# A change to a kernel

A Trainium2 kernel in raw Bass. Each change is traced through the code before it is run; then its result is given, and at the end why.

## The inputs

From the reference program:

~~~python
D_MODEL = 1024
BATCH = 1
SEQ = 512
DEPTH = 2
HEAD_DIM = 64
MLA_HEADS = 8
MLA_NOPE = 64
MLA_ROPE = 32
MLA_V = 64
MLA_Q_LORA = 384
MLA_KV_LORA = 256
ROPE_THETA = 10000.0
SWA_HEADS = 8
SWA_KV_HEADS = 2
SWA_WINDOW = 128
REL_BUCKETS = 32
REL_MAX_DIST = 128
FOX_HEADS = 16
D_FF = 4 * D_MODEL
D_PLE = 256
BLOCK_Q = 128
DN_ALPHA = (2 * DEPTH) ** 0.25
DN_BETA = (8 * DEPTH) ** -0.25
NORM_EPS = 1e-5
NEG_INF = -1e30
N_EVEN = (DEPTH + 1) // 2
N_ODD = DEPTH // 2
EVEN_SPLIT = (MLA_Q_LORA, MLA_KV_LORA, MLA_ROPE, SWA_HEADS * HEAD_DIM,
              SWA_KV_HEADS * HEAD_DIM, SWA_KV_HEADS * HEAD_DIM)
EVEN_IN = MLA_Q_LORA + MLA_KV_LORA + MLA_ROPE + (SWA_HEADS + 2 * SWA_KV_HEADS) * HEAD_DIM
EVEN_MIX = MLA_HEADS * MLA_V + SWA_HEADS * HEAD_DIM
ODD_SPLIT = (FOX_HEADS * HEAD_DIM, FOX_HEADS * HEAD_DIM, FOX_HEADS * HEAD_DIM, FOX_HEADS)
ODD_IN = 3 * FOX_HEADS * HEAD_DIM + FOX_HEADS
ODD_MIX = FOX_HEADS * HEAD_DIM
DEPTH_2 = 1
CHUNK = 64
N_BRANCH = 4
def setup_inputs(seed=0):
    out = dict(first_inputs(seed))
    for name, value in second_inputs(seed + 1).items():
        if name != "x":
            out[name + "_2"] = value
    return out
def setup_inputs(seed=0):
    import zlib
    import numpy as np
    out = dict(_drawn_inputs(seed))
    spreads = {}
    factors = {'ev_q_norm': 8.0,
     'ev_kv_norm': 8.0,
     'ev_sinks': 59.196,
     'ple_b_gate': 5.858,
     'norm_mem_2': 4.621,
     'rel_bias': 3.662,
     'hgrn_norm_2': 4.006,
     'pool_scale_2': 2.9}
    for name, (base, spread) in spreads.items():
        noise = np.random.default_rng([zlib.crc32(name.encode()), seed]).standard_normal(out[name].shape)
        drawn = base * np.exp(spread * noise) if base else spread * noise
        out[name] = __import__('jax').numpy.asarray(drawn.astype(out[name].dtype))
    for name, factor in factors.items():
        out[name] = (out[name] * factor).astype(out[name].dtype)
    return out
~~~

## The kernel

This version passes the check below. Parts that the changes do not touch are left out, as marked.

~~~python
import math
from contextlib import ExitStack
import numpy as np
import concourse.bass as bass
from concourse import mybir
F32, F32R, BF16, I32 = mybir.dt.float32, mybir.dt.float32r, mybir.dt.bfloat16, mybir.dt.int32
ALU, ACT, AX = mybir.AluOpType, mybir.ActivationFunctionType, mybir.AxisListType
P = 128
T = 512
D = 1024
DT = D // P
TT = T // P
# ... lines 13 to 60 left out
        self.now[sem] = self.now.get(sem, 0) + 1
        assert (sem, key) not in self.found, (sem, key)
        self.found[sem, key] = self.now[sem]
    def value(self, sem, key):
        return self.known[sem, key] if self.known is not None else 1
# ... lines 66 to 72 stand in the diff
    cnt = Counts(known)
    ctx = ExitStack()
    with ctx:
        sem = {n: ctx.enter_context(nc.semaphore(n)) for n in SEMS}
# ... lines 77 to 81 left out
        PB = [ctx.enter_context(nc.psum_tensor(f"PB{i}", [P, T], F32)) for i in range(8)]
        base = nc.sbuf_base
        top = [(base + 63) // 64 * 64]
        def at(name, shape, dt, off):
            return nc.alloc_sbuf_tensor_at(name, shape, dt, offset=off)
        def sb(name, shape, dt):
            size = (int(np.prod(shape[1:])) * (2 if dt == BF16 else 4) + 31) // 32 * 32
            h = at(name, shape, dt, top[0])
# ... lines 90 to 96 left out
        XH = sb("XH", [P, DT, T], F32R)
        XL = sb("XL", [P, DT, T], F32R)
        acc_at = top[0]
        ACC = sb("ACC", [P, DT, T], F32)
# ... lines 101 to 103 left out
        ONES = sb("ONES", [P, P], F32)
        ONER = sb("ONER", [P, P], F32R)
# ... lines 106 to 112 left out
        arena = top[0]
        def region(name, shape, dt):
            return sb(name, shape, dt)
# ... lines 116 to 127 left out
        KR = at("KR", [96, T], F32, top[0] - 0)
# ... lines 129 to 133 left out
        V4 = at("V4", [P, TT, T], F32, latent_at)
        Q96 = at("Q96", [96, 8, T], F32, acc_at)
        BIAS = region("BIAS", [P, 8, 256], F32)
        end_a = top[0]
        BAND = at("BAND", [P, 8, 256], F32, end_a - 8192 - 16384)
        top[0] = arena
# ... lines 140 to 144 left out
        XIN = at("XIN", [P, TT, D], F32, acc_at)
# ... lines 146 to 150 left out
        OH = region("OH", [P, DT, T], F32R)
        OL = region("OL", [P, DT, T], F32R)
        end_c = top[0]
        top[0] = arena
# ... lines 155 to 160 stand in the diff
        assert max(end_a, end_b, end_c) <= nc.sbuf_usable_end, (end_a, end_b, end_c, nc.sbuf_usable_end)
        top[0] = mixer
        YH = region("YH", [P, 4, 2, T], F32R)
        YL = region("YL", [P, 4, 2, T], F32R)
# ... lines 165 to 178 left out
        MSK = at("MSK", [P, TT, T], BF16, mixer + 16384)
        end_d = top[0]
        HV = at("HV", [P, TT, NMEM], F32, zone)
        HG = at("HG", [P, 2, T], F32, zone + 4096)
        top[0] = zone2
        QQ = region("QQ", [P, 4, T], F32)
        FC = region("FC", [P, 4, T], F32)
        KK = region("KK", [P, 4, T], F32)
        LMASK = at("LMASK", [P, 8, P], F32, mixer + 16384)
        BONE = region("BONE", [P, P], F32)
        OFF = region("OFF", [P, 3, 4, 8], F32)
        end_e = top[0]
        EE = at("EE", [P, 4, T], F32, acc_at)
        XX = at("XX", [P, 4, T], F32, acc_at + 8192)
        ATT = at("ATT", [P, 4, 10, P], F32, arena)
        MIN = at("MIN", [P, 2, D], F32, acc_at)
        MT = at("MT", [P, DT, NMEM], F32, acc_at + 8192)
        MH = at("MH", [P, DT, NMEM], F32R, mixer)
        ML = at("ML", [P, DT, NMEM], F32R, mixer + 8192)
        SQM = at("SQM", [P, DT, NMEM], F32, arena)
        SQX = at("SQX", [P, DT, T], F32, arena)
        PZ = at("PZ", [P, 2, 528], F32, arena)
        PA = at("PA", [P, 2, 528], F32, arena + 4224)
        PBf = at("PBf", [P, 2, 528], F32, arena + 8448)
        PO = at("PO", [P, 2, T], F32, arena + 12672)
        CNT = at("CNT", [P, 2, T], F32, zone2)
        PW = at("PW", [P, 2, 64], F32, arena + 16768)
        OO = at("OO", [P, 2, T], F32, acc_at)
        OS = at("OS", [P, 2, T], F32, acc_at + 4096)
        H2 = at("H2", [P, 12, T], F32R, arena + 12288 + 8192)
        L2 = at("L2", [P, 12, T], F32R, arena + 12288 + 8192 + 24576)
        GT2 = at("GT2", [P, 2, T], F32, arena)
        HS2 = at("HS2", [P, 4, T], F32, arena + 4096)
# ... lines 212 to 233 left out
        def wait(eng, name, key):
            eng.wait_ge(sem[name], cnt.value(name, key))
        def done(ins, name, key):
            ins.then_inc(sem[name], 1)
            cnt.note(name, key)
# ... lines 239 to 245 left out
        def evac_of(eng, m):
            eng.wait_ge(evac[m % 2], m // 2 + 1)
        def hi_ahead(act, st, k=0, i=0, per=0):
# ... lines 249 to 254 left out
            act.activation(WH[:, s], RAW[:, s], ACT.Copy).then_inc(hi_done[s], 1)
        def lo_ahead(dve, st, k=0, i=0, per=0):
# ... lines 257 to 260 left out
            dve.tensor_tensor(WL[:, s], RAW[:, s], WH[:, s].bitcast(F32), ALU.subtract).then_inc(lo_done[s], 1)
# ... lines 262 to 366 left out
        def dve_max(dve, kind, h, qb):
# ... lines 368 to 375 left out
            if kind == "swa":
# ... lines 377 to 383 left out
                wait(dve, "chain_d", ("mx", n))
                done(dve.tensor_scalar(st[:, 1:2], st[:, 0:1], SINK[:, h:h + 1], -1.0, ALU.max, ALU.mult), "rowmax", n)
            else:
                done(dve.reduce_max(st[:, 0:1], PB[2 + n % 2][:, 0:w], AX.X), "chain_d", ("mx", n))
                wait(dve, "chain_d", ("mx", n))
# ... lines 389 to 404 left out
        def dve_normalise(dve, kind, h, qb):
# ... lines 406 to 408 left out
            if kind == "swa":
                wait(dve, "sinkexp", n)
                done(dve.tensor_tensor(st[:, 2:3], st[:, 2:3], st[:, 3:4], ALU.add), "chain_d", ("sum", n))
                wait(dve, "chain_d", ("sum", n))
            else:
                wait(dve, "score_free", n)
            done(dve.reciprocal(st[:, 0:1], st[:, 2:3]), "chain_d", ("rec", n))
            wait(dve, "chain_d", ("rec", n))
            done(dve.tensor_scalar(PR[:, n % 2, 0:w], PR[:, n % 2, 0:w], st[:, 0:1], None, ALU.mult), "probs_n", n)
        def act_copy_transposed(act, kind, h, qb):
# ... lines 419 to 424 left out
            done(act.activation(PT[:, h % 2, ks[0]:ks[0] + len(ks), qb * P:qb * P + P],
                                PB[4 + n % 2][:, 0:len(ks) * P].rearrange("p (j q) -> p j q", q=P), ACT.Copy), "ptev", n)
        def out_parts(kind):
# ... lines 428 to 430 left out
            return (OH, OL) if kind == "fox" else (XH, XL)
        def act_out(act, kind, pair, tile):
            g = HEAD0[kind] // 2 + pair
            wait(act, "pv", 2 * g + 1)
            done(act.activation(out_parts(kind)[0][:, tile], PB[6][:], ACT.Copy), "o_hi", g)
        def dve_out(dve, kind, pair, tile):
# ... lines 437 to 439 left out
            done(dve.tensor_tensor(ol[:, tile], PB[6][:], oh[:, tile].bitcast(F32), ALU.subtract), "o_lo", g)
# ... lines 441 to 451 left out
        def dve_attend(dve, kind, heads, tile0, between=nothing):
            items = [(h, qb) for h in heads for qb in range(TT)]
            dve_max(dve, kind, *items[0])
            for c, (h, qb) in enumerate(items):
                if c + 1 < len(items):
                    dve_max(dve, kind, *items[c + 1])
                dve_normalise(dve, kind, h, qb)
                if h % 2 == 0 and qb == 1 and c > 1:
                    dve_out(dve, kind, h // 2 - 1, tile0 + h // 2 - 1)
                between(c)
            dve_out(dve, kind, heads[-1] // 2, tile0 + heads[-1] // 2)
        SW = RS[:].rearrange("p (a n) -> p a n", a=2)
        def pe_misc(pe, k, fn):
            if misc_order[k] > 0:
                wait(pe, "misc_free", misc_keys[misc_order[k] - 1])
            done(fn(), "misc", k)
        def small_bank_free(eng, k):
# ... lines 469 to 480 stand in the diff
                x = pe.matmul(PB[7][:], ONES[:], X[:, j], start=j == 0, stop=j == DT - 1)
            done(x, "misc", ("var", key))
        def rsqrt_act(act, key, width, eps, n=T):
            wait(act, "misc", ("var", key))
# ... lines 485 to 487 left out
        def rsqrt_dve(dve, key, width, eps, n=T):
            wait(dve, "misc", ("var", key))
            wait(dve, "rs_exp", key)
            done(dve.tensor_scalar(TMP[:, 0:n], PB[7][:, 0:n], 1.0 / width, eps, ALU.mult, ALU.add), "misc_free", ("var", key))
            done(dve.tensor_tensor(VT[:, 0:n], RS[:, 0:n], RS[:, 0:n], ALU.mult), "chain_d", ("n1", key))
            wait(dve, "misc_free", ("var", key))
            wait(dve, "chain_d", ("n1", key))
            done(dve.scalar_tensor_tensor(VT[:, 0:n], VT[:, 0:n], -0.5, TMP[:, 0:n], ALU.mult, ALU.mult), "chain_d", ("n2", key))
            wait(dve, "chain_d", ("n2", key))
            done(dve.scalar_tensor_tensor(RS[:, 0:n], VT[:, 0:n], 1.5, RS[:, 0:n], ALU.add, ALU.mult), "rsq", key)
            wait(dve, "rsq", key)
        def ln_act(act, key, st):
# ... lines 500 to 507 stand in the diff
            for j in range(DT):
# ... lines 509 to 517 stand in the diff
                     *(("cen", (key, j)) if j < DT - 1 else ("misc_free", ("mean", key))))
            rsqrt_dve(dve, key, D, 1e-5)
            wait(dve, "rsq", key)
            for j in range(DT + 1):
                if j < DT:
                    done(dve.scalar_tensor_tensor(ACC[:, j], ACC[:, j], VEC[:, g + j:g + j + 1], RS[:], ALU.mult, ALU.mult), "norm", (key, j))
                    wait(dve, "norm", (key, j))
                    done(dve.tensor_scalar(X[:, j], ACC[:, j], VEC[:, b + j:b + j + 1], None, ALU.add), "ln_t", (key, j))
                if j > 0:
                    wait(dve, "x_hi", (key, j - 1))
                    done(dve.tensor_tensor(XL[:, j - 1], X[:, j - 1], XH[:, j - 1].bitcast(F32), ALU.subtract), "x_lo", (key, j - 1))
        misc_keys = ["vec", "vec2", ("var", "cq"), ("var", "ckv"), "kswap", "vs", "bandv",
                     *[("qswap", h) for h in range(8)], *[("bandt", k) for k in range(4)], *[("v4", j) for j in range(4)],
                     ("mean", "ln1_0"), ("var", "ln1_0"), ("mean", "ln2_0"), ("var", "ln2_0"),
                     *[("vp", j) for j in range(8)],
                     ("mean", "ln1_1"), ("var", "ln1_1"), ("mean", "ln2_1"), ("var", "ln2_1"),
                     ("var", "mem"), ("mv", 0), ("mv", 1), ("var", "mixpre"), ("pw", 0), ("pw", 1), "iwt", "svt",
                     ("hv", 0), ("hv", 1), ("var", "hg0"), ("var", "hg1"), ("var", "mixpost"), ("var", "ffnpre"),
                     ("var", "ffnpost")]
# ... lines 537 to 546 left out
        SLOT = (0, 4, 7, 9)
        M_MQ = 0
        M_OUT = DT + 12 + 16 + 8 + 48 + 2 + 16
        if LAYERS == 2:
            M_OUT += 1 + 24 + 8 + 48 + 2 + 16
        M_MQ = M_OUT + DT + 4
        if SECOND:
            M_OUT += DT + 4 + 24 + 64 + 8 + sum(2 * n + 8 for n in HID)
        def wview(name, l=0):
            return t[name][l].rearrange("(k p) n -> p k n", p=P)
        n_small = 16 * (3 + len(vec_src) + len(vec2_src))
        HP = 2
        block = ctx.enter_context(nc.Block())
        @block.sync
        def _(sp):
            st = Stream()
# ... lines 563 to 580 left out
            def second_loads():
# ... lines 582 to 584 left out
                wait(sp, "x_new", (1, DT - 1))
# ... lines 586 to 641 left out
            sp.dma_start(SINK, t["ev_sinks"][0:1, :].to_broadcast([P, 8])).then_inc(sem["small_in"], 16)
# ... lines 643 to 677 left out
            if LAYERS == 2:
                W = wview("od_w_in")
                loadn(W[:, :, 3072:3088], 8, 16)
                for j in range(8):
                    for c in range(3):
                        loadn(W[:, :, c * D + j * P:c * D + j * P + P], 8, P)
                    if j == 0:
                        wait(sp, "zeroed", "ones_q")
                        wait(sp, "fox_c", 1)
# ... lines 687 to 698 left out
            for g in range(2):
                for k in range(TT):
                    evac_of(sp, M_OUT + TT * g + k)
# ... lines 702 to 704 left out
        def _(pool):
            done(pool.memset(RAW[:], 0.0), "zeroed", "raw")
            done(pool.memset(VT[:, 0:2 * P], 0.0), "zeroed", "vrow")
            done(pool.memset(ONES[:], 1.0), "zeroed", "ones")
# ... lines 709 to 724 stand in the diff
                wait(pool, "rn", ("mixpre", DT - 1))
                done(pool.memset(PZ[:, :, 0:16], 0.0), "zeroed", "pz")
                done(pool.memset(TMP[:], 1.0), "zeroed", "tmp")
                wait(pool, "zeroed", "tmp")
                done(pool.memset(TMP[:].rearrange("p (c n) -> p c n", n=64)[:, :, 0:1], 0.0), "zeroed", "restart")
                st = Stream()
                st.n = N_RANK
                for c in range(12):
                    lo_ahead(pool, st)
                    st.n += 1
                wait(pool, "ptev", 159)
                wait(pool, "o_lo", 19)
                done(pool.memset(ATT[:], 0.0), "zeroed", "att")
        @block.tensor
        def _(pe):
            st = Stream()
            def turn(key, src, n_in):
                def go():
                    for k in range(n_in):
                        x = pe.transpose(PB[7][:, k * P:k * P + P], src[:, k * P:k * P + P], ID[:])
                    return x
                pe_misc(pe, key, go)
# ... lines 747 to 764 left out
            def squares(key, js):
                def go():
                    for j in js:
                        wait(pe, "sq", j)
                        x = pe.matmul(PB[7][:], ONES[:], PT[:, j // 4, j % 4], start=j == js[0], stop=j == js[-1])
                    return x
                pe_misc(pe, ("var", key), go)
            def sum_squares(key, src, n, width=T, ones=None):
                def go():
                    for j in range(n):
                        wait(pe, "sq2", (key, j))
                        x = pe.matmul(PB[7][:, 0:width], (ONES if ones is None else ones)[:], src[:, j], start=j == 0, stop=j == n - 1)
                    return x
                pe_misc(pe, ("var", key), go)
            def second_pe():
# ... lines 780 to 788 left out
                for c in range(4):
# ... lines 790 to 792 left out
                    if c >= 2:
                        evac_of(pe, st.m - 1)
                        turn(("mv", c - 2), VT, 2)
                sum_squares("mixpre", SQX, DT)
                lin1(8, XH, XL, before=lambda k: wait(pe, "r_lo", ("mixpre", k)))
                for c in range(7):
                    lin1(8, XH, XL)
                pe.wait_ge(sem["pw_in"], 48)
                for j in range(2):
# ... lines 802 to 807 left out
                    pe_misc(pe, ("pw", j), go)
                for key in ("iwt", "svt"):
                    lin1(8, XH, XL)
                    evac_of(pe, st.m - 1)
                    turn(key, VT, 4)
                lin1(8, XH, XL)
# ... lines 814 to 846 left out
                for lv in range(8):
                    wait(pe, "hg_x", (lv, 1)) if lv < 7 else wait(pe, "hg_small", "qk")
# ... lines 849 to 856 left out
                wait(pe, "hg_x", (7, 1))
# ... lines 858 to 864 left out
                wait(pe, "hg_x", (8, 1))
# ... lines 866 to 894 left out
                lin_loop([8], 8, XH, XL, first=lambda k: wait(pe, "r_lo", ("merged", k)))
                sum_squares("mixpost", SQX, DT)
                sum_squares("ffnpre", SQX, DT)
                for c, n in enumerate(HID):
                    hb = sum(HID[:c])
                    for o in range(2):
                        for e in range(2):
                            lin1(8, XH, XL, before=(lambda k: wait(pe, "r_lo", ("ffnpre", k))) if c == o == e == 0 else None)
# ... lines 903 to 951 left out
            wait(pe, "chain_p", "krope")
# ... lines 953 to 975 left out
            def mlp(l):
                for half in range(2):
# ... lines 978 to 983 left out
                    lin_loop([8, 8], 8, HH, HL, first=lambda k: pe.wait_ge(sem["h_lo"], hb + k + 1))
# ... lines 985 to 1023 left out
            for g in range(2):
                j = 4 * g + 3
                wait(pe, *(("hx", ("ffnpost", j)) if SECOND else ("x_new", (LAYERS - 1, j))))
# ... lines 1027 to 1034 left out
        def _(act):
# ... lines 1036 to 1073 left out
            for c in range(4):
                step()
                b, ub = st.bank(0)
                act.activation(QS[:, c], PB[b][:], ACT.Copy).then_inc(evac[b], 1)
# ... lines 1078 to 1081 left out
            act.activation(VT[:], PB[b][:], ACT.Copy).then_inc(evac[b], 1)
# ... lines 1083 to 1085 left out
            for h in range(8):
# ... lines 1087 to 1089 left out
                if h % 2 == 0:
                    wait(act, "misc", ("v4", h // 2 - 1) if h else "vs")
                act.activation(VT[h % 2 * 64:h % 2 * 64 + 64, :], PB[b][64:128], ACT.Copy).then_inc(evac[b], 1)
# ... lines 1093 to 1101 left out
            def mlp(l):
                for half in range(2):
# ... lines 1104 to 1109 left out
                    with act.Fori(0, 4) as i:
                        for k in range(4):
# ... lines 1112 to 1114 left out
                            act.wait_ge(sem["h_lo"], i * 4 + (HP + hb + k - 1))
                            act.activation(HS[:, k % 2], HR[:, k % 2], ACT.Square).then_inc(sem["h_sq"], 1)
                            act.wait_ge(sem["h_sq"], i * 4 + (hb + k + 1))
                            act.activation(HH[:, bass.ds(i * 4 + k, 1), :], HS[:, k % 2:k % 2 + 1], ACT.Copy).then_inc(sem["h_hi"], 1)
# ... lines 1119 to 1121 left out
            def ple(l):
# ... lines 1123 to 1130 left out
                if l < LAYERS - 1:
                    s, u = st.slot(-1)
                    act.wait_ge(used[s], u + 1)
                    for j in range(DT):
                        wait(act, "x_new", (l, j))
# ... lines 1136 to 1150 left out
            def second_act():
# ... lines 1152 to 1161 left out
                wait(act, "misc", ("mv", 0))
# ... lines 1163 to 1172 left out
                for j in range(2):
                    wait(act, "misc", ("pw", j))
# ... lines 1175 to 1177 left out
                wait(act, "misc", "iwt")
# ... lines 1179 to 1190 left out
                wait(act, "misc", "svt")
                copy_out(VT[:])
                wait(act, "misc", ("hv", 0))
# ... lines 1194 to 1197 left out
                wait(act, "hg_small", "lb0")
                done(act.activation(LBV[:, 1], LBV[:, 0], ACT.Exp), "hg_e", "lb")
                def hgrn_logs(c):
                    if c == 9:
                        wait(act, "hg_small", "split")
                        done(act.activation(ACC[:, 0:4], ACC[:, 0:4], ACT.Ln), "hg_e", "ln1")
                        done(act.activation(FC[:], FC[:], ACT.Ln), "hg_e", "ln2")
                    if c == 14:
                        wait(act, "hg_small", "scan")
                        done(act.activation(ACC[:, 0:4], ACC[:, 4:8], ACT.Tanh, scale=0.5), "hg_e", "tanh")
                act_attend(act, "dsa", range(4), 0, hgrn_logs)
                for lv in range(9):
                    wait(act, "hg_d", (lv, 1))
# ... lines 1211 to 1217 left out
                for pr in range(2):
                    rsqrt_act(act, f"hg{pr}", 64, EPS6)
                    wait(act, "hg_small", ("y", pr))
# ... lines 1221 to 1248 left out
                for c, n in enumerate(HID):
                    hb = sum(HID[:c])
                    def pairs(i, per=4):
                        for k in range(4):
# ... lines 1253 to 1259 left out
                            else:
                                b, ub = st.bank(k, i, 4)
                                act.wait_ge(evac[b], ub + 1)
                                act.activation(H2[:, bass.ds(i * 2 + o, 1), :], HS2[:, 2 + o:3 + o], ACT.Copy, scale=0.5).then_inc(sem["h_relu"], 1)
# ... lines 1264 to 1287 left out
            if LAYERS == 2:
                skip()
                wait(act, "fox_c", "neg")
                done(act.activation(FZ[:, 1], FZ[:, 1], ACT.Exp), "chain_a", "fe")
                wait(act, "chain_a", "fe")
                done(act.activation(FZ[:, 1], FZ[:, 1], ACT.Ln, bias=ONES[0:16, 0:1]), "chain_a", "fl")
                def project(j):
# ... lines 1295 to 1309 left out
                    if j:
                        wait(act, "misc", ("vp", j - 1))
                    act.activation(VT[:], PB[b][:], ACT.Copy).then_inc(evac[b], 1)
# ... lines 1313 to 1325 left out
            for g in range(2):
                for k in range(TT):
                    b, ub = st.bank(0)
                    if g == 0 or k % 2:
                        wait(act, "out_t", (k, g))
                        act.activation(OUTT[:, g, k], PB[b][:], ACT.Copy).then_inc(evac[b], 1)
                    st.m += 1
        @block.vector
        def _(dve):
# ... lines 1335 to 1358 left out
            wait(dve, "misc", "vec")
            done(dve.tensor_copy(VEC[:], PB[7][:, 0:P]), "misc_free", "vec")
            wait(dve, "misc", "vec2")
# ... lines 1362 to 1366 left out
            done(dve.tensor_scalar(HB[:, 8:16], VEC[:, g0:g0 + 8], 0.5, None, ALU.mult), "chain_d", "hb")
# ... lines 1368 to 1386 left out
            def rotate(dst, swap_key, out_name, out_key):
                wait(dve, "misc", swap_key)
# ... lines 1389 to 1392 left out
                done(dve.tensor_tensor(dst, dst, COS, ALU.mult), "chain_d", ("rc", swap_key))
                wait(dve, "misc_free", swap_key)
                wait(dve, "chain_d", ("rc", swap_key))
# ... lines 1396 to 1409 left out
            def token_major(key, dst):
                wait(dve, "misc", key)
                done(dve.tensor_copy(dst, PB[7][:].rearrange("p (j n) -> p j n", n=P)), "misc_free", key)
            token_major("vs", VS[:])
            wait(dve, "misc", "bandv")
# ... lines 1415 to 1423 left out
            for k in range(4):
                wait(dve, "misc", ("bandt", k))
# ... lines 1426 to 1450 left out
            def mlp(l):
                for half in range(2):
                    for j in range(2 * half):
                        b, ub = st.bank(0)
                        wait(dve, "pt_hi", (l, j))
                        dve.tensor_tensor(PTL[:, j], PB[b][:], PTH[:, j].bitcast(F32), ALU.subtract).then_inc(evac[b], 1)
                        st.m += 1
                    hb = (2 * l + half) * 16
                    with dve.Fori(0, 4) as i:
                        for k in range(4):
# ... lines 1461 to 1464 left out
                            dve.wait_ge(sem["h_hi"], i * 4 + (hb + k + 1))
                            dve.tensor_tensor(HL[:, bass.ds(i * 4 + k, 1), :], HS[:, k % 2:k % 2 + 1], HH[:, bass.ds(i * 4 + k, 1), :].bitcast(F32), ALU.subtract).then_inc(sem["h_lo"], 1)
# ... lines 1467 to 1469 left out
            def ple(l):
                for o in range(8):
# ... lines 1472 to 1477 left out
                    if o:
                        wait(dve, "x_new", (l, o - 1))
                    dve.scalar_tensor_tensor(GP[:, 0], GT[:, o % 2], 1.0, PB[b][:], ALU.add, ALU.mult).then_inc(evac[b], 1)
                    dve.wait_ge(evac[b], ub + 1)
                    done(dve.scalar_tensor_tensor(X[:, o], GP[:, 0], 0.5, X[:, o], ALU.mult, ALU.add), "x_new", (l, o))
# ... lines 1483 to 1487 left out
            def to_acc_loop(per_out, add):
# ... lines 1489 to 1506 left out
                for k in range(4):
                    s, u = st.slot(k + 3, i, 4)
                    if 4 * u + s < total_tiles:
                        dve.wait_ge(hi_done[s], u + 1)
                        dve.tensor_tensor(WL[:, s], RAW[:, s], WH[:, s].bitcast(F32), ALU.subtract).then_inc(lo_done[s], 1)
# ... lines 1512 to 1538 left out
            def link(ins):
                chains[0] += 1
                done(ins, "chain_d", ("link", chains[0]))
                wait(dve, "chain_d", ("link", chains[0]))
            def second_dve():
# ... lines 1544 to 1551 left out
                for c in range(4):
                    skip()
                    if c >= 2:
                        wait(dve, "misc", ("mv", c - 2))
# ... lines 1556 to 1584 left out
                wait(dve, "misc", "iwt")
                done(dve.tensor_scalar(IWT[:], blocks[:, :, 64:72], 8 ** -0.5, None, ALU.mult), "misc_free", "iwt")
                skip()
                wait(dve, "misc", "svt")
# ... lines 1589 to 1605 left out
                for qb in range(1, TT):
                    link(dve.tensor_tensor(SC[:, qb - 1, qb * P:qb * P + P], SC[:, qb - 1, qb * P:qb * P + P], CHK[:], ALU.add))
# ... lines 1608 to 1618 left out
                for c in range(12):
                    nxt()
                    if c in (8, 9):
                        wait(dve, "misc", ("hv", c - 8))
# ... lines 1623 to 1632 left out
                ends = FC[:].rearrange("p h (c n) -> p h c n", n=64)[:, :, :, 63]
                def hgrn_prepare(c):
                    if c == 0:
                        wait(dve, "hg_e", "gate")
                        link(dve.tensor_scalar(ACC[:, 0:4], ACC[:, 0:4], 1.0, None, ALU.add))
                    elif c <= 4:
                        link(dve.reciprocal(ACC[:, c - 1], ACC[:, c - 1]))
                    elif c == 5:
# ... lines 1641 to 1643 left out
                        link(dve.tensor_tensor(LBV[:, 4], LBV[:, 3], LBV[:, 3], ALU.subtract))
                        link(dve.tensor_scalar(LBV[:, 5], LBV[:, 4], -1.0, 1.0, ALU.mult, ALU.add))
                        link(dve.tensor_scalar(LBV[:, 6], LBV[:, 5], -0.5, None, ALU.mult))
                    elif c == 6:
                        for h in range(4):
                            dve.tensor_scalar(KK[:, h], ACC[:, h], 1.0, LBV[:, 6, h:h + 1], ALU.subtract, ALU.mult)
                            x = dve.tensor_scalar(FC[:, h], ACC[:, h], LBV[:, 5, h:h + 1], LBV[:, 4, h:h + 1], ALU.mult, ALU.add)
                        link(x)
                    elif c == 7:
                        link(dve.tensor_scalar(ACC[:, 0:4], FC[:], 2.0 ** -63, None, ALU.max))
                        link(dve.tensor_scalar(FC[:], FC[:], 1e-30, 2.0 ** 63, ALU.max, ALU.mult))
                    elif c == 8:
                        done(dve.tensor_scalar(FC[:], FC[:], 1.0, None, ALU.min), "hg_small", "split")
                    elif c == 10:
                        wait(dve, "hg_e", "ln2")
                        link(dve.tensor_tensor(ACC[:, 0:4], ACC[:, 0:4], FC[:], ALU.add))
                    elif c == 11:
                        wait(dve, "zeroed", "restart")
                        for h in range(4):
                            x = dve.tensor_tensor_scan(FC[:, h], TMP[:], ACC[:, h], 0.0, ALU.mult, ALU.add)
                        done(x, "hg_small", "scan")
                        wait(dve, "hg_small", "scan")
                    elif c in (12, 13):
                        if c == 12:
                            link(dve.memset(OFF[:], 0.0))
                            link(dve.tensor_copy(OFF[:, 0], ends))
                        lv = c - 11
                        n = 1 << lv
                        for blk in range(0, 8, 2 * n):
                            for k in range(blk + n - 1, blk - 1, -1):
                                if k == blk + n - 1:
                                    link(dve.tensor_copy(OFF[:, lv, :, k], OFF[:, 0, :, k]))
                                else:
                                    link(dve.tensor_tensor(OFF[:, lv, :, k], OFF[:, 0, :, k], OFF[:, lv, :, k + 1], ALU.add))
                            for k in range(blk + n + 1, blk + 2 * n):
                                link(dve.tensor_tensor(OFF[:, lv, :, k], OFF[:, 0, :, k - 1], OFF[:, lv, :, k - 1], ALU.add))
                dve_attend(dve, "dsa", range(4), 0, hgrn_prepare)
                wait(dve, "hg_e", "tanh")
                done(dve.scalar_tensor_tensor(QQ[:], ACC[:, 0:4], 1.0, ACC[:, 4:8], ALU.add, ALU.mult), "hg_small", "qk")
                def halves(t_, lv):
                    v = t_[:].rearrange("p h (b two n) -> p (h b) two n", two=2, n=1 << lv)
                    return v[:, :, 0], v[:, :, 1]
                def decay(lv):
                    if lv:
                        wait(dve, "hg_x", (lv - 1, 1))
                    wait(dve, "hg_small", "qk")
                    if lv < 6:
                        (fl, fr), (el, er) = halves(FC, lv), halves(EE, lv)
                        n = 1 << lv
                        ref = fl[:, :, n - 1:n].to_broadcast(list(fl.shape))
                        done(dve.tensor_tensor(el, ref, fl, ALU.subtract), "hg_d", (lv, 0))
                        done(dve.tensor_tensor(er, fr, ref, ALU.subtract), "hg_d", (lv, 1))
                    else:
                        n = 1 << (lv - 6)
                        f = FC[:].rearrange("p h (b c n) -> p (h b) c n", c=2 * n, n=64)
                        e = EE[:].rearrange("p h (b c n) -> p (h b) c n", c=2 * n, n=64)
                        o = OFF[:, lv - 6].rearrange("p h (b c) -> p (h b) c", c=2 * n)
                        for c in range(2 * n):
                            oc = o[:, :, c:c + 1].to_broadcast(list(f[:, :, c].shape))
                            if c < n:
                                done(dve.tensor_tensor(e[:, :, c], oc, f[:, :, c], ALU.subtract), "hg_d", (lv, "l", c))
                            elif lv == 6:
                                done(dve.tensor_copy(e[:, :, c], f[:, :, c]), "hg_d", (lv, 1))
                            else:
                                done(dve.tensor_tensor(e[:, :, c], oc, f[:, :, c], ALU.add), "hg_d", (lv, 1) if c == 2 * n - 1 else (lv, "r", c))
                def scale_by(lv):
                    wait(dve, "hg_e", lv)
                    if lv:
                        wait(dve, "hg_prod", {7: 27, 8: 33}.get(lv, 4 * lv - 1))
                    (el, er), (xl, xr) = halves(EE, lv), halves(XX, lv)
                    done(dve.tensor_tensor(xl, el, halves(KK, lv)[0], ALU.mult), "hg_x", (lv, 0))
                    done(dve.tensor_tensor(xr, er, halves(QQ, lv)[1], ALU.mult), "hg_x", (lv, 1))
                def keep(q):
                    wait(dve, "hg_prod", q)
                    bank = PB[2 + q % 4][:].rearrange("p (h n) -> p h n", n=P)
                    if q < 32:
                        lv, a = q // 4, q % 4
                        m = LMASK[:, lv:lv + 1].bitcast(I32).to_broadcast([P, 4, P])
                        x = dve.copy_predicated(ATT[:, :, SLOT[a]], m, bank)
                    elif q < 34:
                        x = dve.tensor_copy(ATT[:, :, SLOT[2 * (q - 32)] + 1], bank)
                    else:
                        h = q - 34
                        dve.tensor_copy(ATT[:, h, 2:4], bank[:, 0:2])
                        x = dve.tensor_copy(ATT[:, h, 5:7], bank[:, 2:4])
                    done(x, "hg_read", q)
                    wait(dve, "hg_read", q)
                wait(dve, "zeroed", "att")
                dve.wait_ge(sem["tabb_in"], 32)
                decay(0)
                for lv in range(9):
                    scale_by(lv)
                    if lv < 8:
                        decay(lv + 1)
                    for q in {7: range(28, 34), 8: range(34, 38)}.get(lv, range(4 * lv, 4 * lv + 4)):
                        keep(q)
                for pr in range(2):
                    rsqrt_dve(dve, f"hg{pr}", 64, 1e-6)
                    wait(dve, "hg_e", ("g", pr))
                    g = V2["hgrn_norm_2"] + pr
                    link(dve.tensor_tensor(OO[:, pr], OO[:, pr], RS[:], ALU.mult))
                    link(dve.scalar_tensor_tensor(ACC[:, 4 + pr], ACC[:, 4 + pr], 1.0, HG[:, pr], ALU.add, ALU.mult))
                    done(dve.scalar_tensor_tensor(OO[:, pr], OO[:, pr], VEC2[:, g:g + 1], ACC[:, 4 + pr], ALU.mult, ALU.mult), "hg_small", ("y", pr))
                    wait(dve, "y_hi", ("hg", pr))
                    done(dve.scalar_tensor_tensor(YL[:, 0, pr], OO[:, pr], 0.5, YH[:, 0, pr].bitcast(F32), ALU.mult, ALU.subtract), "y_lo", ("hg", pr))
                for n, br in enumerate(BRANCHES):
                    with dve.Fori(0, 4) as i:
                        for k in range(4):
                            lo_ahead(dve, st, k, i, 4)
                            if k % 2:
# ... lines 1754 to 1759 left out
                                dve.scalar_tensor_tensor(GP[:, o], GT[:, o], 1.0, PB[b][:], ALU.add, ALU.mult).then_inc(evac[b], 1)
# ... lines 1761 to 1763 left out
                                if n:
                                    x = dve.scalar_tensor_tensor(tile, gp, 0.5, tile, ALU.mult, ALU.add)
# ... lines 1766 to 1770 left out
                lows("merged", ACC, XH, XL)
                to_acc_loop(1, False)
                rsqrt_dve(dve, "mixpost", D, 1e-6)
                evac_of(dve, st.m - 1)
                evac_of(dve, st.m - 2)
# ... lines 1776 to 1779 left out
                lows("ffnpre", ACC, XH, XL)
                for c, n in enumerate(HID):
                    hb = sum(HID[:c])
                    with dve.Fori(0, n // 2) as i:
                        for k in range(4):
# ... lines 1785 to 1787 left out
                            if k % 2 == 0:
                                dve.wait_ge(sem["gate_s"], i * 2 + (hb + o + 1))
                                dve.wait_ge(sem["hsp"], i * 2 + (hb + o + 1))
                                dve.scalar_tensor_tensor(HS2[:, o], GT2[:, o], 1.0, PB[b][:], ALU.add, ALU.mult).then_inc(evac[b], 1)
                                dve.wait_ge(evac[b], ub + 1)
                            else:
                                lin_ready(dve, st, k, i, 4)
                                dve.tensor_tensor(HS2[:, 2 + o], HS2[:, o], PB[b][:], ALU.mult).then_inc(evac[b], 1)
                                dve.wait_ge(sem["h_relu"], i * 2 + (hb + o + 1))
                                tile = bass.ds(i * 2 + o, 1)
                                dve.scalar_tensor_tensor(L2[:, tile, :], HS2[:, 2 + o:3 + o], 0.5, H2[:, tile, :].bitcast(F32), ALU.mult, ALU.subtract).then_inc(sem["hsp"], 1)
# ... lines 1799 to 1802 left out
                evac_of(dve, st.m - 1)
                evac_of(dve, st.m - 2)
                scaled_on("ffnpost", V2["norm_ffn_post_2"])
            for k in range(HP):
                dve.tensor_copy(STAT[:, 44 + k:45 + k], ONES[:, 0:1]).then_inc(sem["gate_t"], 1)
                dve.tensor_copy(STAT[:, 46 + k:47 + k], ONES[:, 0:1]).then_inc(sem["hsp"], 1)
            lbc = V2["lb_logits_2"]
            done(dve.tensor_tensor(LBV[:, 0], VEC2[:, lbc:lbc + 4], VEC2[:, lbc:lbc + 4], ALU.subtract), "hg_small", "lb0")
            for k in range(HP):
                dve.tensor_copy(STAT[:, 41 + k:42 + k], ONES[:, 0:1]).then_inc(sem["h_lo"], 1)
# ... lines 1813 to 1817 left out
            if LAYERS == 2:
                step()
                b, ub = st.bank(0)
                dve.tensor_scalar(FZ[:, 0], PB[b][0:16], BF, None, ALU.add).then_inc(evac[b], 1)
                dve.wait_ge(evac[b], ub + 1)
                nxt()
                done(dve.scalar_tensor_tensor(FZ[:, 1], FZ[:, 0], -1.0, FZ[:, 0], ALU.mult, ALU.min), "fox_c", "neg")
                wait(dve, "chain_a", "fl")
                done(dve.scalar_tensor_tensor(FZ[:, 2], FZ[:, 0], 0.0, FZ[:, 1], ALU.min, ALU.subtract), "chain_d", "flog")
                wait(dve, "chain_d", "flog")
                done(dve.memset(FZ[:, 0], 1.0), "chain_d", "fone")
                wait(dve, "chain_d", "fone")
                done(dve.tensor_tensor_scan(FZ[:, 3], FZ[:, 0], FZ[:, 2], 0.0, ALU.mult, ALU.add), "fox_c", 0)
                wait(dve, "fox_c", 0)
                done(dve.tensor_scalar(FZ[:, 4], FZ[:, 3], -1.0, None, ALU.mult), "fox_c", 1)
# ... lines 1833 to 1849 left out
            for g in range(2):
                for k in range(TT):
                    b, ub = st.bank(0)
                    if g == 1 and k % 2 == 0:
                        wait(dve, "out_t", (k, g))
# ... lines 1855 to 1876 left out
~~~

## The check

Each version is built for the chip and then run in the instruction-level simulator with its race detector on. The run must end, and the outputs must be finite and agree with the reference within bounds. A version can fail by a data race, a semaphore race, a deadlock, NaN or inf, wrong values, a read of memory that it has not written, or a refusal by the build. The simulator fills memory that was never written with NaN and refuses most reads of bytes that still belong to an earlier tile.

## Change 1, to the kernel above

~~~diff
--- before.py
+++ after.py
@@ -66,7 +66,7 @@
 SEMS = """const_in x_in small_in relb_in band_out band_in aug_in aug2_in y_out p_in wb_in xt ident x_hi x_lo zeroed
  misc misc_free cc sq kr qs k2 vt sums rs_ln rs_exp rsq norm n_hi n_lo qrope kn vtok
  scores score_free biased rowmax probs probs_n ptrans ptev pv o_hi o_lo smax sinkexp bias_dve bandv
- a_hi a_lo mean cen sqr var ln_t ln_b x_new h_relu h_sq h_hi h_lo fz fl fox_c fq fk chain_d chain_a chain_p out_t out_s
+ sum7 sum8 mean cen sqr var ln_t ln_b x_new h_relu h_sq h_hi h_lo fz fl fox_c fq fk chain_d chain_a chain_p out_t out_s
  gate_t gate_s pt_hi pt_lo mem_in tabb_in sq2 rn r_hi r_lo pooled pw_in y_hi y_lo ix ixr ixs topk hsp hg_x hg_prod hg_read
  hg_e hg_d hg_o hg_small hx""".split()
 def program(nc, known, t):
@@ -155,6 +155,7 @@
         PIN = at("PIN", [P, TT, 256], F32, end_b)
         PTH = at("PTH", [P, 2, T], F32R, end_b + 4096)
         PTL = at("PTL", [P, 2, T], F32R, end_b + 8192)
+        SM = at("SM", [P, 2, T], F32, arena + 88 * 1024)
         GT = at("GT", [P, 2, T], F32, arena + 12288)
         GP = at("GP", [P, 2, T], F32, arena + 16384)
         OUTT = at("OUTT", [P, 2, TT, T], F32, xh_at)
@@ -469,12 +470,8 @@
             if misc_order[k] > 0:
                 wait(eng, "misc_free", misc_keys[misc_order[k] - 1])
         def ln_pe(pe, key):
-            small_bank_free(pe, ("mean", key))
-            for j in range(DT):
-                wait(pe, "a_lo", (key, j))
-                pe.matmul(PB[7][:], ONER[:], XH[:, j], start=j == 0, stop=False)
-                x = pe.matmul(PB[7][:], ONER[:], XL[:, j], start=False, stop=j == DT - 1)
-            done(x, "misc", ("mean", key))
+            wait(pe, "sum8", key)
+            pe_misc(pe, ("mean", key), lambda: pe.matmul(PB[7][:], ONES[:], SM[:, 1], start=True, stop=True))
             wait(pe, "misc_free", ("mean", key))
             for j in range(DT):
                 wait(pe, "sqr", (key, j))
@@ -500,8 +497,6 @@
             evac_of(act, st.m - 2)
             evac_of(act, st.m - 1)
             for j in range(DT):
-                done(act.activation(XH[:, j], ACC[:, j], ACT.Copy), "a_hi", (key, j))
-            for j in range(DT):
                 wait(act, *(("cen", (key, j)) if j < DT - 1 else ("misc_free", ("mean", key))))
                 done(act.activation(X[:, j], ACC[:, j], ACT.Square), "sqr", (key, j))
             rsqrt_act(act, key, D, EPS5)
@@ -509,9 +504,8 @@
                 wait(act, "ln_t", (key, j))
                 done(act.activation(XH[:, j], X[:, j], ACT.Copy), "x_hi", (key, j))
         def ln_dve(dve, key, g, b):
-            for j in range(DT):
-                wait(dve, "a_hi", (key, j))
-                done(dve.tensor_tensor(XL[:, j], ACC[:, j], XH[:, j].bitcast(F32), ALU.subtract), "a_lo", (key, j))
+            wait(dve, "sum7", (key, DT - 2))
+            done(dve.tensor_tensor(SM[:, 1], SM[:, 0], ACC[:, DT - 1], ALU.add), "sum8", key)
             wait(dve, "misc", ("mean", key))
             for j in range(DT):
                 done(dve.scalar_tensor_tensor(ACC[:, j], PB[7][:], -1.0 / D, ACC[:, j], ALU.mult, ALU.add),
@@ -709,16 +703,27 @@
             done(pool.memset(EPS5[:], 1e-5), "zeroed", "eps")
             done(pool.memset(STAT[0:64, 48:56], NEG), "zeroed", "relb")
             done(pool.memset(KR[0:64, :], 0.0), "zeroed", "kr")
+            def sums(key, m):
+                evac_of(pool, m)
+                for j in range(1, DT - 1):
+                    evac_of(pool, m + j)
+                    if j > 1:
+                        wait(pool, "sum7", (key, j - 1))
+                    done(pool.tensor_tensor(SM[:, 0], SM[:, 0] if j > 1 else ACC[:, 0], ACC[:, j], ALU.add), "sum7", (key, j))
             wait(pool, "zeroed", "kr")
             wait(pool, "kr", "rot")
             wait(pool, "misc_free", ("bandt", 3))
             for h in range(8):
                 x = pool.tensor_copy(K96[64:96, h], KR[64:96, :])
             done(x, "chain_p", "krope")
+            sums("ln1_0", DT + 28)
+            sums("ln2_0", DT + 28 + 50)
             if LAYERS == 2:
                 wait(pool, "x_lo", ("ple0", DT - 1))
                 done(pool.memset(QA[64:66, :, :, :], 1.0), "zeroed", "ones_k")
                 done(pool.memset(KA[64:66, :, :, :], 1.0), "zeroed", "ones_q")
+                sums("ln1_1", DT + 28 + 8 + 66 + 25)
+                sums("ln2_1", DT + 28 + 8 + 66 + 25 + 50)
             if SECOND:
                 wait(pool, "x_new", (1, DT - 1))
                 done(pool.memset(EPS6[:], 1e-6), "zeroed", "eps6")
~~~

### Trace

1. The diff, hunk by hunk.
   - SEMS: `a_hi a_lo` become `sum7 sum8`.
   - SBUF: `SM` is added, [P,2,T] F32, 4096 bytes at `arena + 90112`.
   - `ln_pe`: sixteen split matmuls on XH/XL into PB[7] become one matmul of `ONES` with `SM[:, 1]`.
   - `ln_act`: the copies ACC to XH that raised `a_hi` go.
   - `ln_dve`: the eight `XL` subtractions go. A wait on `sum7` and one add, SM[:,0] + ACC[:,7] into SM[:,1], come in.
   - Pool: `sums` waits on `evac` and adds ACC[:,0..6] into SM[:,0]. It is called four times with evacuation numbers.

2. Do the numbers name the right evacuations? `sums("ln1_0", DT + 28)` starts at m=36. `M_OUT` opens with 8+12+16=36 before its 8, which agrees. The MLP adds 48 and 2: output 36..43, first half 16+8 (44..67), two PT evacuations and 16 hidden (68..85), then 86..93. 36+50=86 is the last ACC pass. After that 16 for ple gives 110, then 1+24 gives 135, and 8+28+8+66+25=135. ln2_1 is 185, with output 185..192 and ple to 208. The constants match.

3. Does each Pool add see finished data? `evac_of(pool, m)` waits `evac[m%2] >= m//2+1`. For ln1_0, j=1 needs evac[0]>=19 (m=36) and evac[1]>=19 (m=37), and writes SM[:,0]=ACC0+ACC1. At j=4 the wait is for m=40, evac[0]>=21, and then `sum7` (key,3) is held before the add. At j=6 it is m=42, evac[0]>=22. The loop is `range(1, DT - 1)`, so j ends at 6 and m=43 (evac[1]>=22) is never awaited by Pool. Columns 0..6 are covered, and that an evacuation means ACC is written is shown by `ln_act`, which reads ACC after the last two. In-place SM[:,0] is guarded by `sum7`, as the Trainium skill on GPSIMD asks for a wait between dependent Pool instructions where cores differ. Operands are SBUF F32, legal for Pool.

4. Can Pool's new position stall anything? Before `sums("ln1_0")` Pool raises `krope`, which PE awaits. After it come `x_lo ple0` and the ones memsets, later than ln2_0. `ones_k`/`ones_q` precede `sums("ln1_1")`. The SECOND work waits on `x_new` of layer 1, after ln2_1. Each sum depends only on earlier evacuations, and ln on the sum. No cycle is found.

5. PE side. `wait(pe, "sum8", key)` precedes `pe_misc`, which awaits the prior `misc_free` and signals `misc` ("mean", key), the key `misc_keys` already lists. `start=True, stop=True` opens a fresh group in PB[7]. ONES is F32, memset by Pool and used in the variance matmuls with F32 data. The result is the column sum on all partitions, and DVE scales by -1/D. The value is right, with fp32 operands.

6. ACT side. The copies to XH go. `sqr` still waits `cen` before reading ACC[:,j], and `x_hi` rewrites XH after `ln_t`. XL is written after `x_hi`. Nothing printed reads the removed split apart from the old mean matmul.

7. SM's bytes: arena+90112 to 94208. H2/L2 end at arena+20480+49152=69632, below it. Most of the sizes behind region ends a, b, c, and the weight buffers, are on lines left out, so overlap with OH/OL or PTL cannot be formed from print. SM[:,0] is first written by Pool at j=1, SM[:,1] by DVE, so neither half is read before its write under that name. Reuse by the next key follows many evacuations later, after PE signalled `misc`.

8. DVE side. `wait(dve, "sum7", (key, DT - 2))` is (key,6), followed by `tensor_tensor(SM[:, 1], SM[:, 0], ACC[:, DT - 1], ALU.add)`. SM[:,0] is closed by that wait. Who orders ACC[:,7]? It is the product of evacuation m+7, made inside the vector block, so by DVE itself. Does DVE's queue order suffice? The Trainium skill on VectorE states that the DRAIN does not make a same-engine read after write safe, and that the tail of the tile just written was read stale without a semaphore. So a completed increment must be seen.

9. Which increments does DVE see before the add? `sum7` (key,6) carries Pool's knowledge of m..m+6, by step 3, so evac[1]>=22 for m=43 is not implied. In the old code the first act of `ln_dve` was `wait(dve, "a_hi", (key, j))`. ACT raised `a_hi` only after `evac_of(act, st.m - 1)`, so the completion of m+7 reached DVE through ACT. That path is removed with the block. ACT still awaits st.m-1, but its next signal to DVE is after `cen`, which comes later than the add.

10. Could a wait in the evacuation code close it? The loop that writes ACC[:,7] and the callers of `ln_dve` are left out. The printed second branch, after `to_acc_loop(1, False)` and `rsqrt_dve`, adds `evac_of(dve, st.m - 1)` and `evac_of(dve, st.m - 2)` for itself, which indicates that `to_acc_loop` does not end with such a wait. The printed `lo_ahead` tail waits on `hi_done`, an ACT weight signal, not on DVE's own ACC write. Elsewhere each dependent DVE pair is fenced: `wait(dve, "norm", (key, j))`, `link`, `dve.wait_ge(evac[b], ub + 1)` in `ple`. The new add has no such fence in print.

11. Weighing. Evacuation numbers, Pool order, PE group and values close. SM's placement stays open because the region sizes are not printed. The printed lines leave the read of ACC[:,7] unordered with DVE's write of evacuation m+7, in every layer norm and first at ln1_0. The forecast is a data race reported there, with the remaining doubt in the hidden loop lines.

Verdict before the run: it fails with a data race (chance of passing: 30 in 100).

### Result

The version failed with a data race.

~~~text
RaceCondition: Single-core race (core 0)
READ(ACC_55) without proper synchronization with prior op WRITE(ACC_55) which is DVE instruction #475, but this READ is only synchronized with DVE instructions through #473.
Prior Instruction I-12950 : DVE TensorScalarPtr out=[dt.float32@ACC_55_set:R[DVE_tmp_12948][[4096, 128], [1, 512]]] in=[dt.float32@X_52_set:R[DVE_tmp_12951][[4096, 128], [1, 512]], 1.4142135623730951, dt.float32@PB1_set:[[512, 128], [1, 512]]] op0=AluOpType.mult reverse0=False op1=AluOpType.add reverse1=False apply_transpose=False is_tensor_scalar_addr=False is_scalar_tensor_tensor=True is_tensor_tensor_scan=False negate_second_output=False  update:S[evac1]++1
Current Instruction I-12956 : DVE TensorTensor wait:S[sum7]>=6 out=[dt.float32@SM_101_set+512:[[1024, 128], [1, 512]]] in=[dt.float32@SM_101_set:[[1024, 128], [1, 512]], dt.float32@ACC_55_set+3584:[[4096, 128], [1, 512]]] op=AluOpType.add  update:S[sum8]++1
~~~

## Trying a fix

Steps 8 and 9 found this fault. The READ is the `sum8` add I-12956, with `ACC_55_set+3584` as `ACC[:, 7]`; the unseen WRITE is DVE #475, whose `evac1` increment nobody awaits. The wait `sum7>=6` covers DVE only through #473, so the last Pool signal must carry evacuation m+7.

~~~diff
--- before.py
+++ after.py
@@ -708,4 +708,6 @@
                 for j in range(1, DT - 1):
                     evac_of(pool, m + j)
+                    if j == DT - 2:
+                        evac_of(pool, m + DT - 1)
                     if j > 1:
                         wait(pool, "sum7", (key, j - 1))
~~~

Pool now awaits m+7 (43 for ln1_0, so `evac[1]` at least 22) before `sum7` (key, 6), and DVE learns of that write through its existing wait, in all four layer norms. The evacuation needs no Pool sum, so no cycle arises, and no `sum7` count changes. The main remaining risk is the placement of SM against regions whose place rests on left-out lines, such as OH/OL or PIN, which this first race could have hidden. Chance of passing: 72 in 100.

The patched version passed the check.

The run confirms the missing order and that SM's placement passes the check; it was not run on a chip. The patch cures the fault but also holds Pool's j = 6 add, which does not read `ACC[:, 7]`, behind evacuation m+7, an order that add does not need. A wait in `ln_dve` before the add would also do, so "the last Pool signal must carry evacuation m+7" is too strong. "nobody awaits" is false: ACT runs `evac_of(act, st.m - 1)`.

## Why change 1 failed

The deciding rule is in the message, and the Trainium skill on VectorE agrees: the DRAIN does not make a same-engine read after write safe. Before the change, `wait(dve, "a_hi", (key, j))` carried the order through ACT. The skill adds that one intervening DVE op removes the stale read. Whether one falls between the write and the add is not printed, so harm on a chip is unclear (not run).

The trace in hindsight. Steps 8 and 9 decided it and hold: DVE's own write of evacuation m+7, and the lost `a_hi` path through ACT. The message bears out the first and the diff shows the second. The starts 36, 86, 135 and 185 of step 2 also serve the patched version, whose added wait builds on them and passes.

Step 10 rested on left-out lines: whether the loop that writes ACC ends with a wait on its own last write. The message settles that no such wait covers the add. Step 7 left the placement of `SM` open; the patched version does not change that placement and passes the simulator with `SM` in use.

To carry over. When a change removes a hand-off through another engine, list the completions that hand-off carried, and check that each operand of the new instruction, including one written earlier by the same VectorE, is still covered by a wait.
